# A change to a kernel

A Trainium2 kernel in Tile. Each change is traced through the code before it is run; then its result is given, and at the end why.

## The inputs

From the reference program:

~~~python
D_MODEL = 1024
BATCH = 1
SEQ = 256
DEPTH = 2
N_MIXERS = 2
POOL_WINDOWS = (2, 4, 8, 16)
POOL_GROUPS = len(POOL_WINDOWS)
POOL_GROUP_DIM = D_MODEL // POOL_GROUPS
N_HEADS = 16
N_KV_GROUPS = 4
HEADS_PER_GROUP = N_HEADS // N_KV_GROUPS
HEAD_DIM = D_MODEL // N_HEADS
Q_DIM = N_HEADS * HEAD_DIM
KV_DIM = N_KV_GROUPS * HEAD_DIM
N_BRANCHES = 3
IN_PROJ_DIM = Q_DIM + 2 * N_BRANCHES * KV_DIM + N_BRANCHES * N_HEADS
CMP_STRIDE = 16
CMP_BLOCK = 2 * CMP_STRIDE
CMP_HIDDEN = 2 * HEAD_DIM
SEL_BLOCK = 64
SEL_TOP_N = 16
WINDOW = 512
Q_BLOCK = 64
FORCE_BONUS = 1.0e3
NEG_INF = -1.0e30
ROPE_THETA = 10000.0
ATTN_SCALE = HEAD_DIM ** -0.5
D_FF = 2816
N_EXPERTS = 8
TOP_K = 2
D_FF_EXPERT = 3584
LN_EPS = 1e-5
ALPHA = (2 * DEPTH) ** 0.25
BETA = (8 * DEPTH) ** -0.25
kernel_name = "hybrid_pool_nsa_moe_deepnorm"
_drawn_inputs = setup_inputs
def setup_inputs(seed: int = 0) -> dict:
    key = jax.random.key(seed)
    keys = iter(jax.random.split(key, 32))
    nrm = lambda shape, s: jax.random.normal(next(keys), shape, jnp.float32) * s
    na = (DEPTH + 1) // 2
    nb = DEPTH // 2
    return {
        "x": nrm((BATCH, SEQ, D_MODEL), 1.0),
        "ln_g": 1.0 + nrm((DEPTH, 2, D_MODEL), 0.05),
        "ln_b": nrm((DEPTH, 2, D_MODEL), 0.02),
        "pool_w": nrm((na, POOL_GROUPS, POOL_GROUP_DIM, POOL_GROUP_DIM), BETA * POOL_GROUP_DIM ** -0.5),
        "pool_scale": 1.0 + nrm((na, D_MODEL), 0.1),
        "nsa_w_in": nrm((nb, D_MODEL, IN_PROJ_DIM), D_MODEL ** -0.5),
        "nsa_pe_k": nrm((nb, CMP_BLOCK, HEAD_DIM), 0.1),
        "nsa_w1_k": nrm((nb, CMP_BLOCK * HEAD_DIM, CMP_HIDDEN), (CMP_BLOCK * HEAD_DIM) ** -0.5),
        "nsa_w2_k": nrm((nb, CMP_HIDDEN, HEAD_DIM), CMP_HIDDEN ** -0.5),
        "nsa_pe_v": nrm((nb, CMP_BLOCK, HEAD_DIM), 0.1),
        "nsa_w1_v": nrm((nb, CMP_BLOCK * HEAD_DIM, CMP_HIDDEN), (CMP_BLOCK * HEAD_DIM) ** -0.5),
        "nsa_w2_v": nrm((nb, CMP_HIDDEN, HEAD_DIM), CMP_HIDDEN ** -0.5),
        "nsa_w_out": nrm((nb, Q_DIM, D_MODEL), BETA * Q_DIM ** -0.5),
        "ffn_w_gu": nrm((na, D_MODEL, 2 * D_FF), D_MODEL ** -0.5),
        "ffn_w_down": nrm((na, D_FF, D_MODEL), BETA * D_FF ** -0.5),
        "moe_router": nrm((nb, D_MODEL, N_EXPERTS), D_MODEL ** -0.5),
        "moe_w_gu": nrm((nb, N_EXPERTS, D_MODEL, 2 * D_FF_EXPERT), D_MODEL ** -0.5),
        "moe_w_down": nrm((nb, N_EXPERTS, D_FF_EXPERT, D_MODEL), BETA * D_FF_EXPERT ** -0.5),
    }
def setup_inputs(seed=0):
    import zlib
    import numpy as np
    out = dict(_drawn_inputs(seed))
    spreads = {}
    factors = {'nsa_pe_k': 23.788, 'nsa_pe_v': 4.115}
    for name, (base, spread) in spreads.items():
        noise = np.random.default_rng([zlib.crc32(name.encode()), seed]).standard_normal(out[name].shape)
        drawn = base * np.exp(spread * noise) if base else spread * noise
        out[name] = __import__('jax').numpy.asarray(drawn.astype(out[name].dtype))
    for name, factor in factors.items():
        out[name] = (out[name] * factor).astype(out[name].dtype)
    return out
~~~

## The kernel

This version passes the check below. Parts that the changes do not touch are left out, as marked.

~~~python
import math
from contextlib import ExitStack
import numpy as np
import concourse.bass as bass
import concourse.tile as tile
from concourse import mybir
from concourse._compat import with_exitstack
F32 = mybir.dt.float32
F32R = mybir.dt.float32r
BF16 = mybir.dt.bfloat16
I32 = mybir.dt.int32
U32 = mybir.dt.uint32
# ... lines 13 to 15 left out
P = 128
T = 256
D = 1024
KC = 8
# ... lines 20 to 25 left out
HD = 64
NE = 8
FE = 3584
SMALL = 64
# ... lines 30 to 32 left out
ALPHA = 4.0 ** 0.25
# ... lines 34 to 37 left out
_COLS = {}
def _layout():
    at = 0
# ... lines 41 to 48 left out
def constants():
    c = np.zeros((P, _NCOL), np.float32)
    def put(name, a):
        at, n = _COLS[name]
# ... lines 53 to 79 left out
    for G in range(2):
# ... lines 81 to 89 left out
    A = np.zeros((P, 4, T), np.float32)
# ... lines 91 to 102 left out
class Units:
    def __init__(self, nc, hl):
        self.nc, self.hl = nc, hl
        self.specs, self.high, self.ready, self.kept, self.at = [], [], [], {}, 0
        self.once, self.raw, self.base = [], [], 0
    def add(self, src, n=2048, own=None, name=None, whole=False):
        self.specs.append((src, n, own, name, whole))
    def fetch(self, k=1):
        for _ in range(k):
# ... lines 112 to 133 left out
    def low(self, k=1, pool=False):
        for _ in range(k):
            if not self.high:
                return
            H, L, raw, n, name = self.high.pop(0)
            if L is not None:
                eng = self.nc.gpsimd if pool else self.nc.vector
                eng.tensor_sub(L[:, :n], raw[:, :n], H[:, :n].bitcast(F32))
            if name is None:
                self.ready.append((H, L))
            else:
                self.kept[name] = (H, L)
    def ahead(self, k=1, pool=False):
        for _ in range(k):
# ... lines 148 to 152 left out
    def take(self, name=None):
        return self.ready.pop(0) if name is None else self.kept.pop(name)
@with_exitstack
def hybrid_trunk(ctx: ExitStack, tc: tile.TileContext, a, out):
# ... lines 157 to 159 left out
    cp = ctx.enter_context(tc.tile_pool(name="cp", bufs=1))
    actp = ctx.enter_context(tc.tile_pool(name="actp", bufs=1))
    lnp = ctx.enter_context(tc.tile_pool(name="lnp", bufs=1))
    small = ctx.enter_context(tc.tile_pool(name="small", bufs=2))
    rp = ctx.enter_context(tc.tile_pool(name="rp", bufs=1))
# ... lines 165 to 167 left out
    W = Units(nc, front.enter_context(tc.tile_pool(name="hlp", bufs=3)))
    W.raw = [(rawp, "raw")]
    nkeep = _COLS["upper"][0]
    keep = cp.tile([P, nkeep], F32, name="keep")
    ncst = _COLS["pool0"][0] - nkeep
    cst = front.enter_context(tc.tile_pool(name="cstp", bufs=1)).tile([P, ncst], F32, name="cst")
    def C(name, rows=P):
        at, n = _COLS[name]
        return keep[:rows, at:at + n] if at < nkeep else cst[:rows, at - nkeep:at - nkeep + n]
    ident = C("ident")
    TS = [slice(t * P, (t + 1) * P) for t in range(2)]
    NS = [slice(n * 512, (n + 1) * 512) for n in range(2)]
# ... lines 180 to 233 left out
    def layer_norm(r, x, fs, gb, dst, i, after=None):
# ... lines 235 to 242 left out
    def transposed(src, t, q, H, L, bank, later=False):
# ... lines 244 to 249 left out
        def low():
            nc.vector.tensor_sub(L[:, 4 * q:4 * q + 4, TS[t]], v, hd.bitcast(F32))
# ... lines 252 to 254 left out
    ND = NFC // 2
    LAST = 4
# ... lines 257 to 291 left out
        for G in range(4):
# ... lines 293 to 303 left out
    with tc.tile_pool(name="psf", bufs=2, space=PSUM) as psf:
# ... lines 305 to 310 left out
        with tc.tile_pool(name="poolp", bufs=1) as pp:
            at = _COLS["pool0"][0]
# ... lines 313 to 368 left out
        with tc.tile_pool(name="ffnp", bufs=2) as fp:
# ... lines 370 to 411 left out
            ws = {i: W.take("dn" if i == ND - LAST else None) for i in range(ND - LAST, ND)}
# ... lines 413 to 454 left out
        npool = nsa.enter_context(tc.tile_pool(name="nsap", bufs=1))
        wp = nsa.enter_context(tc.tile_pool(name="nsaw", bufs=4, reuse_waits="tile"))
# ... lines 457 to 466 left out
        def rope(pu):
# ... lines 468 to 470 left out
            nc.vector.tensor_mul(t1.rearrange("p (t h d) -> p t h d", t=2, d=32),
                                 pu.rearrange("p (t h d) -> p t h d", t=2, d=32),
                                 cos[:, :, None, :].to_broadcast([P, 2, 8, 32]))
            sb = sin[:, :, None, :].to_broadcast([P, 2, 4, 32])
# ... lines 475 to 480 left out
        def keys_high(b, q3):
            tag = "p1" if b else "hl"
            kH = wp.tile([P, 8, 2, HD], F32R, tag=tag, name=f"kH{b}", bufs=2)
            nc.scalar.activation(kH, q3[:, :, None, :].to_broadcast([P, 8, 2, HD]), AF.Copy)
            return kH
        def keys_low(b, q3, kH):
            tag = "p1" if b else "hl"
            kL = wp.tile([P, 8, 2, HD], F32R, tag=tag, name=f"kL{b}", bufs=2)
            nc.vector.tensor_sub(kL, q3[:, :, None, :].to_broadcast([P, 8, 2, HD]), kH.bitcast(F32))
# ... lines 490 to 501 left out
        def queries_split(u, q3):
            hl = wp.tile([P, 8, 2, HD], F32R, tag="hl", name=f"hlq{u}", bufs=2)
            nc.scalar.activation(hl[:, :, 0, :], q3, AF.Copy)
            nc.vector.tensor_sub(hl[:, :, 1, :], q3, hl[:, :, 0, :].bitcast(F32))
            return hl
        def queries_flip(u, hl, tr):
            for t in range(2):
                pt = tr(f"qt{u}{t}")
                for i in range(4):
                    nc.tensor.transpose(pt[:, i * P:(i + 1) * P].bitcast(F32R),
                                        hl[:, 4 * t + i].rearrange("p s d -> p (s d)"), identR)
                dst = qT[u // 2][:, 4 * (u % 2):4 * (u % 2) + 4, TS[t]]
                nc.scalar.activation(dst, pt.rearrange("p (h n) -> p h n", h=4), AF.Copy)
        vv = npool.tile([P, 2, 2, NG, HD], F32, name="vv")
        def values_in(b, pu):
            nc.scalar.activation(vv[:, b].rearrange("p t g d -> p (t g d)"), pu, AF.Copy)
        def compress_in(s, pu):
            kd = wp.tile([P, 2, 4, 2, HD], F32, tag="hl", name=f"kd{s}", bufs=2)
            nc.scalar.activation(kd.rearrange("p t g s d -> p (t g) s d"),
                                 pu.rearrange("p (a d) -> p a d", d=HD)[:, :, None, :].to_broadcast([P, 8, 2, HD]),
# ... lines 522 to 531 left out
        gates = npool.tile([P, 2, NH, 3], F32, name="gates")
        WH, WL = (w[:, :384].rearrange("p (c n) -> p c n", c=KC) for w in W.take())
        pg = fbank("acc", "pgate")
        for c in range(KC):
            mm3(pg[:48, :T], WH[:, c, :], WL[:, c, :], xH[:, c, :], xL[:, c, :], c == 0, c == KC - 1)
# ... lines 537 to 542 left out
        hl = queries_split(0, q3)
        kL1 = keys_low(1, q3b, kH1)
        W.fetch(1)
        nc.scalar.activation(gT, pg[:48, :T], AF.Tanh, scale=0.5)
        w = W.take()
# ... lines 548 to 551 left out
        W.low(1)
        values_in(1, pu)
        queries_flip(0, hl, tr)
        W.fetch(1)
        w = W.take()
# ... lines 557 to 560 left out
        for t in range(2):
            nc.tensor.transpose(pg2[:, t * 48:(t + 1) * 48], gT[:, TS[t]], ident[:48, :48])
        keys_flip(1, 1, kL1, kTL, tr)
        nc.vector.tensor_scalar(gates.rearrange("p t h b -> p (t h b)"), pg2[:, :96], 0.5, 0.5,
                                op0=ALU.mult, op1=ALU.add)
        W.fetch(1)
        project(w, pu, 1)
        kd = {0: compress_in(0, pu)}
        W.low(1)
    psn = nsa.enter_context(tc.tile_pool(name="psn", bufs=1, space=PSUM, reuse_waits="tile"))
    def bank(tag, name):
        return psn.tile([P, 512], F32, tag=tag, name=name, bufs={"S": 3, "T": 2, "O": 2, "A": 1}[tag])
    def tr(name):
        return bank("T", name)
    def unit(name, tag="A"):
        w = W.take()
        pu = bank(tag, name)
# ... lines 578 to 581 left out
    kcX = npool.tile([P, NG, 2, 16], F32R, name="kcX")
    vbd = npool.tile([P, 2, 4, P], F32, name="vbd")
    pcT = npool.tile([P, 2, T], F32, name="pcT")
    for s in range(2):
        nc.gpsimd.memset(kcT[s][:, 512:], 0.0)
    def compress_flip(s):
        for t in range(2):
            pt = bank("T", f"kct{s}{t}")
            for g in range(4):
                nc.tensor.transpose(pt[:, g * P:(g + 1) * P], kd[s][:, t, g].rearrange("p s d -> p (s d)"), ident)
            src = pt.rearrange("p (g n s) -> p g n s", g=4, s=2)
            dst = kcT[s][:, :512].rearrange("p (g n) -> p g n", g=4)[:, :, t * 64:(t + 1) * 64]
            nc.scalar.copy(dst[0:64], src[0:64, :, :, 0])
            nc.vector.tensor_copy(dst[64:128], src[64:128, :, :, 1])
    h1 = {}
    stack = npool.tile([P, 64], F32, name="stack")
    even = npool.tile([P, 64], F32, name="even")
    nc.gpsimd.tensor_add(stack, ident[:, :64], ident[:, 64:])
# ... lines 600 to 606 stand in the diff
            r = slice(j % 2 * 64, j % 2 * 64 + 64)
            nc.tensor.matmul(ph[r, :P], win, w1[s][:, j, :], start=j < 2, stop=j > 13)
        for j in range(16):
            r = slice(j % 4 * 32, j % 4 * 32 + 32)
            nc.tensor.matmul(ph[r, P:2 * P], cw[:, s, j:j + 1].to_broadcast([P, 32]), w1[s][:, j, :],
                             start=j < 4, stop=j > 11)
        hs = wp.tile([P, 2 * P], F32, tag="e1", name=f"hs{s}")
        nc.scalar.copy(hs, ph[:, :2 * P])
        return ph, hs
    def silu_part(s, h):
        ph, hs = h
        nc.tensor.matmul(ph[:, 256:320], hs[:, :P], stack, start=True, stop=False)
        nc.tensor.matmul(ph[:, 256:320], hs[:, P:], even, start=False, stop=True)
        th = wp.tile([P, 64], F32, tag="e1", name=f"th{s}")
        nc.scalar.activation(th, ph[:, 256:320], AF.Tanh)
        return th
    def silu_rest(s, h, th):
        h1[s] = wp.tile([P, 64], F32, tag="e1", name=f"h1{s}")
        nc.vector.scalar_tensor_tensor(h1[s], th, 1.0, h[0][:, 256:320], op0=ALU.add, op1=ALU.mult)
    def silu(s, h):
        silu_rest(s, h, silu_part(s, h))
    def second(s):
        pk = bank("T" if s else "S", f"pkc{s}")
# ... lines 630 to 633 left out
    def ckeys(kc):
# ... lines 635 to 637 left out
        nc.vector.tensor_mul(t1, pv, C("ccos", 64)[:, None, :].to_broadcast([64, 2, 32]))
        for z in range(2):
            nc.vector.tensor_mul(t2[:, z, :], pv[:, 1 - z, :], C("csin", 64))
# ... lines 641 to 643 left out
        t1b = t1.rearrange("p s d -> p (s d)")[:, None, :].to_broadcast([64, 2, HD])
# ... lines 645 to 647 left out
    def ckeys_flip(kh):
        pt = bank("T", "pkcT")
# ... lines 650 to 653 left out
    def cvalues_spread(vc):
        rep = C("rep", 64).rearrange("p (G r) -> p G r", G=2)
        pr = bank("T", "prep")
        for G in range(2):
            nc.tensor.matmul(pr[:, G * 64:(G + 1) * 64], rep[:, G, :], vc, start=True, stop=True)
        for G in range(2):
            nc.vector.tensor_mul(vbd[:, G].rearrange("p c (s d) -> p (c s) d", s=2),
                                 pr[:, None, G * 64:(G + 1) * 64].to_broadcast([P, 8, HD]),
                                 C("bd")[:, :, None].to_broadcast([P, 8, HD]))
    def cscores(G):
        pc = bank("T", f"pc{G}")
# ... lines 665 to 669 left out
    def cmasked(G, pc):
        sc = wp.tile([P, 2, 8, 16], F32, tag="e1", name=f"sc{G}")
        s3 = sc.rearrange("p t h n -> p (t h) n")
        mk = C("maskc").rearrange("p (t n) -> p t n", t=2)[:, :, None, :].to_broadcast([P, 2, 8, 16])
        p4 = pc.rearrange("p (t h z n) -> p t h z n", t=2, z=2, n=16)
        nc.vector.tensor_add(sc, p4[:, :, :, 0, :], mk)
        nc.vector.tensor_add(sc, p4[:, :, :, 1, :], sc)
        return sc
    def cweights(G, sc):
        s3 = sc.rearrange("p t h n -> p (t h) n")
        mx = wp.tile([P, 16], F32, tag="e0", name=f"cmx{G}", bufs=12)
        nc.vector.reduce_max(mx, s3, axis=AX.X)
        nc.vector.tensor_sub(s3, s3, mx[:, :, None].to_broadcast([P, 16, 16]))
        nc.scalar.activation(sc, sc, AF.Exp, scale=SCALE)
    def cnormal(G, sc):
        s3 = sc.rearrange("p t h n -> p (t h) n")
# ... lines 686 to 689 left out
        nc.vector.tensor_mul(sm, sm, C("anyc")[:, :, None].to_broadcast([P, 2, 8]))
        nc.vector.tensor_mul(s3, s3, sm.rearrange("p t h -> p (t h)")[:, :, None].to_broadcast([P, 16, 16]))
    def cflip(G, sc):
        pt = bank("T", f"pct{G}")
        for t in range(2):
            nc.tensor.transpose(pt[:, TS[t]], sc[:, t].rearrange("p h n -> p (h n)"), ident)
        nc.vector.tensor_copy(pcT[:, G, :], pt[:, :T])
    st = {}
    def scores(k):
# ... lines 699 to 702 left out
        causal = causB[:, None, :].to_broadcast([P, 2, P])
        for part in range(3):
            s = z["s", part] = bank("S", f"s{k}{part}")
            K, q = (T, TS[1]) if part else (P, TS[0])
            for n, i in enumerate((j, j + 2) if part == 0 else (j + 2 * (part - 1),)):
# ... lines 708 to 712 left out
    def maxima(k, part):
        z = st[k]
        K = T if part else P
        at = slice(2 + 2 * part, 4 + 2 * part) if part else slice(0, 4)
        nc.vector.reduce_max(z["mx"][:, at], z["s", part].rearrange("p (h k) -> p h k", k=K), axis=AX.X)
        nc.vector.tensor_scalar(z["nm"][:, at], z["mx"][:, at], -SCALE, None, op0=ALU.mult)
# ... lines 719 to 726 left out
    def weigh(k):
# ... lines 728 to 734 left out
        for b in range(2):
            for n, p in ((0, "p0"), (4, "p1")):
                for i in range(2):
                    c = 2 * i + b
                    if b:
                        nc.scalar.mul(z[p][:, c, :], z[p][:, c, :], f[:, n + c:n + c + 1])
                    else:
                        nc.vector.tensor_scalar(z[p][:, c, :], z[p][:, c, :], f[:, n + c:n + c + 1], None, op0=ALU.mult)
    wx = actp.tile([P, 4, 512], F32, tag="x1", name="wx")
    wx2 = npool.tile([P, 2, 512], F32, name="wx2")
    nw = []
    def flip(k, part, eng):
        z = st[k]
        pt = bank("T", f"pt{k}{part}")
        if part < 2:
            for i in range(2):
                nc.tensor.transpose(pt[:, i * T:i * T + P], z["p0"][:, 2 * i + part, :], ident)
                nc.tensor.transpose(pt[:, i * T + P:(i + 1) * T], z["p1"][:, 2 * i + part, 0:P], ident)
        else:
            for b in range(2):
                for i in range(2):
                    nc.tensor.transpose(pt[:, (2 * b + i) * P:(2 * b + i + 1) * P], z["p1"][:, 2 * i + b, P:], ident)
# ... lines 757 to 764 left out
    def apply(g):
        po[g] = bank("O", f"po{g}")
# ... lines 767 to 776 left out
    def finish(g):
        if g == 0:
            for z in range(2):
                oo[z] = kp.tile([P, KC, T], F32R, tag=f"o{z}", name=f"o{'HL'[z]}")
        for ch in range(2):
            c = 2 * g + ch
            nc.tensor.matmul(po[g][:, ch * T:(ch + 1) * T], vbd[:, c // 4, c % 4, :], pcT[:, c // 4, :],
                             start=False, stop=ch == 1)
        ov = po[g].rearrange("p (c q) -> p c q", c=2)
        s = slice(2 * g, 2 * g + 2)
        nc.scalar.activation(oo[0][:, s, :], ov, AF.Copy)
        nc.vector.tensor_sub(oo[1][:, s, :], ov, oo[0][:, s, :].bitcast(F32))
    wt = []
    def wout(u, t, n):
        WH, WL = (z.rearrange("p (k n) -> p k n", k=2) for z in wt[u])
        for k in range(2):
# ... lines 793 to 799 stand in the diff
        weigh(k)
        if first is not None:
# ... lines 802 to 807 stand in the diff
            maxima(k + 1, 0)
        flip(k, 2, nc.scalar)
        if then is not None:
            then()
        if fetch:
            W.fetch(1)
        if more:
            exps(k + 1, 0)
            for part in (1, 2):
                maxima(k + 1, part)
                exps(k + 1, part)
        return between() if between is not None else None
    wgb = rp.tile([P, KC, 2, NE], F32, name="wgb")
    lsum = rp.tile([P, 2, NE], F32, name="lsum")
    gbc = wp.tile([P, 2, KC], F32, tag="e1", name="gbc")
    ones = rp.tile([P, 1], F32, name="ones")
    wr = wp.tile([P, KC, NE], F32, tag="e1", name="wr")
    nc.gpsimd.dma_start(gbc, a["ln_col"])
    nc.gpsimd.dma_start(wr, a["moe_router"].rearrange("p (c e) -> p c e", e=NE))
# ... lines 827 to 836 stand in the diff
    scores(0)
    for part in range(3):
        maxima(0, part)
        exps(0, part)
    pu = unit("pq1")
    W.low(1)
    W.fetch(1)
    hl = queries_split(1, rope(pu))
# ... lines 845 to 851 stand in the diff
        W.low(1)
        return unit("pq2")
    pu = step(1, first=lambda: silu(0, ph), between=first_step)
    kh = ckeys(second(0))
    def second_step():
        ckeys_flip(kh)
        hl = queries_split(2, rope(pu))
        W.low(1)
        return hl
    hl = step(2, between=second_step)
    ph = hidden(1)
    sc = cmasked(0, cscores(0))
    half = silu_part(1, ph)
    queries_flip(2, hl, tr)
    def third_step():
        w = W.take()
        pu = bank("A", "pq3")
        project(w, pu, 0)
        kv = second(1)
        project(w, pu, 1)
# ... lines 872 to 888 stand in the diff
    wout(0, 0, 0)
    router_sums()
    queries_flip(3, hl, tr)
    wt.append(W.take())
# ... lines 893 to 902 stand in the diff
    for u in range(2):
        wout(u, 0, 1)
    def last_step():
        for n in range(2):
# ... lines 907 to 913 stand in the diff
    for u in range(2):
        wout(u, 1, 1)
    for n in range(2):
        W.fetch(1)
        W.low(1, pool=True)
    comb = rp.tile([P, 2, NE], F32, name="comb")
    slot = rp.tile([P, 2, NE], F32, name="slot")
    flag = rp.tile([P, 1], I32, name="flag")
    most = rp.tile([P, 1], F32, name="most")
# ... lines 923 to 927 left out
    combP = rp.tile([P, 2, NE], F32, name="combP")
# ... lines 929 to 936 left out
    x3 = actp.tile([P, 2, D], F32, tag="x1", name="x3")
    xT = kp.tile([P, KC, T], F32, tag="kTL", name="x3T")
    pl = [bank("O", f"plog{t}") for t in range(2)]
    norm = [Norm(x3[:, t, :], x2[:, t, :], [acc[t, 0], acc[t, 1]], gb, x3[:, t, :], f"2{t}") for t in range(2)]
    def router_flip(t, q):
        pt = bank("T", f"rt{t}{q}")
        for j in range(4):
            c = 4 * q + j
            nc.tensor.transpose(pt[:, j * P:(j + 1) * P], x3[:, t, c * P:(c + 1) * P], ident)
        nc.scalar.copy(xT[:, 4 * q:4 * q + 4, TS[t]], pt.rearrange("p (c n) -> p c n", n=P))
    def products(t, q):
        for c in range(4 * q, 4 * q + 4):
            nc.tensor.matmul(pl[t][:, :NE], xT[:, c, TS[t]], wgb[:, c, 0, :], start=c == 0, stop=c == KC - 1)
    def route(t):
        l = lo[:, t, :]
        return [
            lambda: nc.vector.scalar_tensor_tensor(l, lsum[:, 0, :], norm[t].mv[:, 0:1], pl[t][:, :NE],
                                                   op0=ALU.mult, op1=ALU.add),
            lambda: nc.vector.scalar_tensor_tensor(l, l, norm[t].rstd, lsum[:, 1, :], op0=ALU.mult, op1=ALU.add),
# ... lines 956 to 958 left out
            lambda: nc.vector.tensor_tensor(oh[:, t], C("iota8")[:, None, :].to_broadcast([P, 2, NE]),
                                            fi[:, t, :, None].to_broadcast([P, 2, NE]), op=ALU.is_equal),
            lambda: nc.vector.tensor_add(sel[:, t, :], oh[:, t, 0, :], oh[:, t, 1, :])]
    xsH = actp.tile([P, 2, D], F32R, tag="xTH", name="xsH")
    xsL = actp.tile([P, 2, D], F32R, tag="xTL", name="xsL")
# ... lines 964 to 968 left out
    for q in range(2):
        router_flip(0, q)
    norm[0].scale({3: lambda: norm[0].centre(0), 6: lambda: norm[0].centre(1)})
    wout(3, 1, 0)
    norm[1].half(0)
    products(0, 0)
    wout(2, 1, 1)
    products(0, 1)
    router_flip(1, 0)
# ... lines 978 to 984 stand in the diff
        z()
    norm[1].half(1)
# ... lines 987 to 992 stand in the diff
        nc.scalar.activation(xsH[:, 1, NS[h]], x3[:, 1, NS[h]], AF.Copy)
    mids = [lambda: halves(0), None, None, lambda: halves(1), None, None, None]
    for z, m in zip(route(1), mids):
        z()
        if m is not None:
            m()
    pr = bank("S", "prank")
    nc.tensor.matmul(pr[:, 0:8], upB, sel[:, 0, :], start=True, stop=True)
    nc.tensor.matmul(pr[:, 8:16], onesB, sel[:, 0, :], start=True, stop=False)
# ... lines 1002 to 1004 left out
    nc.vector.scalar_tensor_tensor(slot.rearrange("p t e -> p (t e)"), sel.rearrange("p t e -> p (t e)"), -BIG,
                                   pr[:, 0:16], op0=ALU.mult, op1=ALU.add)
    nc.vector.tensor_copy(cnt, pr[:, 16:24])
    W.low(1, pool=True)
# ... lines 1009 to 1011 left out
    def psum(tag, name):
        return ps.tile([P, 512], F32, tag=tag, name=name, bufs={"A": 4, "B": 2, "C": 2}[tag])
    experts = ctx.enter_context(ExitStack())
    def pool(name, n=1):
        return experts.enter_context(tc.tile_pool(name=name, bufs=n, reuse_waits="tile"))
# ... lines 1017 to 1021 left out
    W.once = r(m1) + r(m1b, 2) + r(m2, 3) + [(mh[k], "raw") for k in (2, 5, 1, 4, 0, 3)] + r(m1c, 2) + r(m1x) + [(actp, "x")] + \
        r(lnp, tag="ln") + r(rawp, 4)
    W.raw = [z for z in W.once if z[1] != "x"]
    W.base = W.at
    def onehot(p):
        dd = dp.tile([P, ncst], F32R, tag="moed", name=f"dd{p}")[:, :640].rearrange("p (t s) -> p t s", t=2)
        for t in range(2):
            if p + 1 < NE:
                of = slotP[:, t, p + 1:p + 2] if p else slot[:, t, 0:1]
                nc.vector.tensor_scalar(dd[:, t, :192], C("iotaE"), of, None, op0=ALU.is_equal)
            if p:
                nc.vector.tensor_scalar(dd[:, t, 192:].rearrange("p (k s) -> p k s", k=2),
                                        C("iota")[:, None, :SMALL].to_broadcast([P, 2, SMALL]), slotP[:, t, p:p + 1],
                                        None, op0=ALU.is_equal)
        return dd
    def gather(p, dd, xe, cs, tag="C"):
        pt = psum(tag, f"ga{p}{cs[0]}")
        lo, hi = (96, 192) if p == 0 else (96, 256) if p + 1 < NE else (192, 256)
        n = hi - lo
        for j, c in enumerate(cs):
            for z, xs in enumerate((xsH, xsL)):
                for t in range(2):
                    nc.tensor.matmul(pt[:, j * n:(j + 1) * n], xs[:, t, c * P:(c + 1) * P], dd[:, t, lo:hi],
                                     start=t + z == 0, stop=t + z == 2)
        v = pt[:, :len(cs) * n].rearrange("p (c n) -> p c n", n=n)
        at = slice(cs[0], cs[-1] + 1)
        if p + 1 < NE:
            nc.scalar.activation(xe[0][:, at, :], v[:, :, :CAP], AF.Copy)
        if p:
            nc.vector.tensor_copy(xe[1][:, at, :], v[:, :, n - SMALL:])
    def slots(p):
        return [mp.tile([P, KC, n], F32, tag=f"xe{n}", name=f"xe{n}_{p}") for n in (CAP, SMALL)]
    def back(p, dd):
        dt_ = mp.tile([P, 3, 2, P], F32R, tag="dt", name=f"dt{p}", bufs=2)
        for ks in ((0, 1), (2,)):
            if ks == (2,) if p == 0 else ks != (2,) and p + 1 == NE:
                continue
            pt = psum("C", f"dt{p}{ks[0]}")
            for k in ks:
                for t in range(2):
                    i = k - ks[0]
                    nc.tensor.transpose(pt[:, (2 * i + t) * P:(2 * i + t + 1) * P].bitcast(F32R),
                                        dd[:, t, (0, 64, 192)[k]:(128, 192, 320)[k]], identR)
            n = 2 * P * len(ks)
            nc.scalar.activation(dt_.rearrange("p k t n -> p (k t n)")[:, 2 * P * ks[0]:2 * P * ks[0] + n], pt[:, :n],
                                 AF.Copy)
        return dt_
# ... lines 1069 to 1079 stand in the diff
        nc.vector.tensor_scalar(w2[:, :, 0], w2[:, :, 1], 1.0, None, op0=ALU.add)
        nc.vector.reciprocal(w2[:, :, 0], w2[:, :, 0])
        nc.vector.tensor_mul(w2[:, :, 1], w2[:, :, 1], w2[:, :, 0])
        for t in range(2):
            nc.vector.tensor_scalar(comb[:, t, :], oh[:, t, 0, :], w2[:, t, 0:1], None, op0=ALU.mult)
            nc.vector.scalar_tensor_tensor(comb[:, t, :], oh[:, t, 1, :], w2[:, t, 1:2], comb[:, t, :],
                                           op0=ALU.mult, op1=ALU.add)
    def order():
        key = part[:, 0, 0, :]
        nc.vector.scalar_tensor_tensor(key, cnt, 8.0, C("iota8"), op0=ALU.mult, op1=ALU.add)
        nc.vector.memset(key[:, 0:1], -1.0)
        nc.vector.tensor_tensor(perm, key[:, None, :].to_broadcast([P, NE, NE]),
                                key[:, :, None].to_broadcast([P, NE, NE]), op=ALU.is_lt)
        nc.vector.reduce_sum(rank, perm, axis=AX.X)
        nc.vector.tensor_scalar(key, rank, 5.0, -7.0, op0=ALU.is_ge, op1=ALU.mult)
        nc.vector.scalar_tensor_tensor(rank, rank, 2.0, key, op0=ALU.mult, op1=ALU.add)
        nc.vector.tensor_tensor(perm, rank[:, None, :].to_broadcast([P, NE, NE]),
                                C("places")[:, :, None].to_broadcast([P, NE, NE]), op=ALU.is_equal)
        nc.vector.tensor_mul(part[:, 0], perm, C("iota8")[:, None, :].to_broadcast([P, NE, NE]))
        nc.vector.reduce_sum(rank, part[:, 0], axis=AX.X)
        nc.vector.tensor_copy(orderI, rank)
    def placed():
        for src, dst in ((slot, slotP), (comb, combP)):
            for t in range(2):
                nc.vector.tensor_mul(part[:, t], perm, src[:, t, None, :].to_broadcast([P, NE, NE]))
            nc.vector.reduce_sum(dst.rearrange("p t e -> p (t e)"), part.rearrange("p t k e -> p (t k) e"), axis=AX.X)
        nc.vector.tensor_mul(part[:, 0], perm, cnt[:, None, :].to_broadcast([P, NE, NE]))
        nc.vector.reduce_sum(rank, part[:, 0], axis=AX.X)
        nc.vector.tensor_sub(rank, rank, C("caps"))
        nc.vector.reduce_max(most, rank, axis=AX.X)
        nc.vector.tensor_scalar(flag, most, 0.0, None, op0=ALU.max)
# ... lines 1111 to 1121 stand in the diff
        px = None if p % 2 else psum("A", f"m{p}{G}x")
        def main(w, c, at):
            xs = xe[1][:, c, :] if p % 2 else xe[0][:, c, EXT:]
            for b in range(nb):
                for g in range(2):
                    i = (nb + b if g == 0 else b) * 512 + at
                    nc.tensor.matmul(pa[b][g * SMALL:(g + 1) * SMALL, :], xs, w[:, i:i + 512],
                                     start=c == 0, stop=c == KC - 1)
        def rest(w, c, at):
            n = 256 * nb
            for k in range(4):
# ... lines 1133 to 1147 stand in the diff
            nc.scalar.activation(s, pa[b][SMALL:, :], AF.Silu)
            nc.vector.tensor_mul(s, s, pa[b][:SMALL, :])
        if px is not None:
            s = h[SMALL:, :256 * nb]
            nc.scalar.activation(s, px[:SMALL, :256 * nb], AF.Silu)
            nc.vector.tensor_mul(s, s, px[SMALL:, :256 * nb])
        step()
        return h
    def flip_e(p, G, h):
        nj = 8 if G < 3 else 4
        hT = mp.tile([P, 8, CAP], F32, tag="hT", name=f"hT{p}{G}", bufs=2)
        pt = psum("C", f"fl{p}{G}")
        for j in range(nj):
            nc.tensor.transpose(pt[:, j * SMALL:(j + 1) * SMALL], h[:SMALL, j * P:(j + 1) * P], ident[:SMALL, :SMALL])
        nc.scalar.copy(hT[:, :nj, EXT:], pt[:, :nj * SMALL].rearrange("p (c n) -> p c n", n=SMALL))
        if p % 2 == 0:
            pt = psum("C", f"fx{p}{G}")
            for j in range(nj // 2):
                nc.tensor.transpose(pt[:, j * SMALL:(j + 1) * SMALL], h[SMALL:, j * P:(j + 1) * P],
                                    ident[SMALL:, SMALL:])
            nc.vector.tensor_copy(hT[:, :nj, :EXT].rearrange("p (b j) n -> p j b n", b=2),
                                  pt[:, :nj * EXT].rearrange("p (j b n) -> p j b n", b=2, n=EXT))
        return hT
    def down_e(p, G, hT, pd):
        last = p == NE - 1 and G == 3
        def main(w, j, at):
            for n in range(2):
                nc.tensor.matmul(pd[0][n * SMALL:(n + 1) * SMALL, :], hT[:, j, EXT:], w[:, at + n * 512:at + (n + 1) * 512],
                                 start=G == 0 and j == 0, stop=G == 3 and j == 3)
        def rest(w, j, at):
            for n in range(2):
# ... lines 1179 to 1191 stand in the diff
            froms = [(slice(0, P), 0, pd[0])]
        else:
            lower, upper = slice(0, SMALL), slice(SMALL, P)
            froms = [(lower, 0, pd[0]), (upper, 0, pd[1]), (lower, 1, pd[1]), (upper, 1, pd[0])]
# ... lines 1196 to 1212 stand in the diff
            turn = p % 2 == 0 and p + 1 < NE
            h = gate_up_e(p, G, xe)
            if turn and G == 2:
                def prepare(p=p):
                    nxt["dd"] = onehot(p + 1)
                fill.append(prepare)
            if turn and G == 3:
                nxt["xe"] = slots(p + 1)
                for cs in (range(3), range(3, 6), range(6, 8)):
                    fill.append(lambda cs=cs, p=p: gather(p + 1, nxt["dd"], nxt["xe"], cs, "A"))
            hT = {}
            if (p, G) == (NE - 1, 3):
                fill += [lambda: None, lambda p=p, G=G, h=h, hT=hT: hT.update(z=flip_e(p, G, h))]
            more = late() if late is not None else []
            while fill and p + G:
                fill.pop(0)()
            if turn and G == 3:
                nxt["dt"] = back(p + 1, nxt["dd"])
            if (p, G) == (0, 0):
                dt_ = back(0, dd)
                fill.append(lambda p=p, G=G, h=h, hT=hT: hT.update(z=flip_e(p, G, h)))
            elif (p, G) != (NE - 1, 3):
                hT["z"] = flip_e(p, G, h)
            if more:
                fill += [lambda: None] + more
            if G == 0:
                pd = [psum("B", f"pd{p}{n}") for n in range(1 if p % 2 else 2)]
            def late(p=p, G=G, hT=hT, pd=pd, dt_=dt_):
                down_e(p, G, hT["z"], pd)
                return combine(p, pd, dt_) if G == 3 and p + 1 < NE else []
        if turn:
            xe, dt_ = nxt["xe"], nxt["dt"]
    gb = ln_load(3, nc.sync)
    late()
    last = [Norm(yacc[:, t, :], None, None, None, yacc[:, t, :], f"3{t}") for t in range(2)]
    y = actp.tile([P, 2, D], F32, tag="x", name="ylast")
    nc.scalar.copy(y[:, 0, :512], pd[0])
    for t in range(2):
        for n in range(2):
            pt = psum("A", f"cb{NE - 1}{t}{n}")
            r = slice(n * SMALL, (n + 1) * SMALL)
            nc.tensor.matmul(pt, dt_[r, 2, t, :].bitcast(F32), y[r, 0, :512], start=True, stop=True)
            if t and not n:
                nc.scalar.mul(y[:, 1, NS[n]], pt, combP[:, t, NE - 1:NE])
                nc.gpsimd.tensor_add(yacc[:, t, NS[n]], yacc[:, t, NS[n]], y[:, 1, NS[n]])
            else:
                nc.vector.scalar_tensor_tensor(yacc[:, t, NS[n]], pt, combP[:, t, NE - 1:NE], yacc[:, t, NS[n]],
                                               op0=ALU.mult, op1=ALU.add)
                last[t].half(n)
    last[1].half(0)
    experts.close()
    most_reg = nc.values_load(flag[0:1, 0:1], min_val=0, max_val=T)
    with tc.If(most_reg > 0):
        with tc.tile_pool(name="ovp", bufs=1) as op_, tc.tile_pool(name="oraw", bufs=4) as oraw:
            combO = op_.tile([P, 2, NE], F32, name="combO")
            nc.vector.tensor_copy(combO[:, :, 0:1], comb[:, :, 0:1])
            nc.vector.tensor_copy(combO[:, :, 1:], combP[:, :, 1:])
            nc.vector.tensor_copy(slotP[:, :, 0:1], slot[:, :, 0:1])
            for e, first in [(e, f) for e in range(NE) for f in ((SMALL,) if e % 2 else (CAP, CAP + P))]:
                dd = op_.tile([P, 2, P], F32R, tag="dd", name=f"odd{e}{first}")
                dt_ = op_.tile([P, 2, P], F32, tag="dt", name=f"odt{e}{first}")
                xe = op_.tile([P, KC, P], F32, tag="xe", name=f"oxe{e}{first}")
                pt = psum("C", f"odt{e}{first}")
                for t in range(2):
                    nc.vector.tensor_scalar(dd[:, t, :], C("iota"), float(first),
                                            slotP[:, t, e:e + 1], op0=ALU.add, op1=ALU.is_equal)
                    nc.tensor.transpose(pt[:, t * P:(t + 1) * P].bitcast(F32R), dd[:, t, :], identR)
                nc.vector.tensor_copy(dt_.rearrange("p t n -> p (t n)"), pt[:, :2 * P])
                for q in range(2):
                    pt = psum("C", f"oga{e}{first}{q}")
                    for j in range(4):
                        c = 4 * q + j
                        for t in range(2):
                            for z, xs in enumerate((xsH, xsL)):
                                nc.tensor.matmul(pt[:, j * P:(j + 1) * P], xs[:, t, c * P:(c + 1) * P], dd[:, t, :],
                                                 start=t == 0 and z == 0, stop=t == 1 and z == 1)
                    nc.vector.tensor_copy(xe[:, 4 * q:4 * q + 4, :], pt.rearrange("p (c n) -> p c n", n=P))
                pd = [psum("B", f"opd{e}{first}{n}") for n in range(2)]
                for G in range(4):
                    nb, nu = (2, 8) if G < 3 else (1, 4)
                    pa = [psum("A", f"om{e}{first}{G}{b}") for b in range(2 * nb)]
                    for u in range(nu):
                        w = oraw.tile([P, 2048], F32, tag="raw", name=f"ow{e}{first}{G}{u}")
                        nc.sync.dma_start(w, of_expert("moe_gu", e, 8 * G + u)())
                        for k in range(8 // nu):
                            c = u * (8 // nu) + k
                            for b in range(2 * nb):
                                nc.tensor.matmul(pa[b], xe[:, c, :], w[:, k * 1024 + b * 512:k * 1024 + (b + 1) * 512],
                                                 start=c == 0, stop=c == KC - 1)
                    h = op_.tile([P, 1024], F32, tag="h", name=f"oh{e}{first}{G}")
# ... lines 1303 to 1306 left out
                    for q in range(nb):
                        pt = psum("C", f"ofl{e}{first}{G}{q}")
                        for j in range(4):
                            nc.tensor.transpose(pt[:, j * P:(j + 1) * P],
                                                h[:, (4 * q + j) * P:(4 * q + j + 1) * P], ident)
                        nc.vector.tensor_copy(hT[:, 4 * q:4 * q + 4, :], pt.rearrange("p (c n) -> p c n", n=P))
                    for u in range(2 * nb):
                        w = oraw.tile([P, 2048], F32, tag="raw", name=f"owd{e}{first}{G}{u}")
# ... lines 1315 to 1320 left out
                y = op_.tile([P, D], F32, tag="y", name=f"oy{e}{first}")
                for n in range(2):
                    nc.vector.tensor_copy(y[:, n * 512:(n + 1) * 512], pd[n])
                for t in range(2):
                    for n in range(2):
                        s = slice(n * 512, (n + 1) * 512)
                        pt = psum("C", f"ocb{e}{first}{t}{n}")
                        nc.tensor.matmul(pt, dt_[:, t, :], y[:, s], start=True, stop=True)
                        nc.vector.scalar_tensor_tensor(yacc[:, t, s], pt, combO[:, t, e:e + 1], yacc[:, t, s],
                                                       op0=ALU.mult, op1=ALU.add)
                for t in range(2):
                    for n in range(2):
                        last[t].half(n)
    for n in last:
        n.gb = gb
    last[0].scale(dict(enumerate(last[1].steps())))
    minus = small.tile([P, 1], F32, tag="v", name="minus")
    nc.vector.scalar_tensor_tensor(minus, last[0].mv[:, 0:1], -1.0, last[0].rstd, op0=ALU.mult, op1=ALU.mult)
    for h, s in enumerate(NS):
        nc.scalar.activation(yacc[:, 0, s], yacc[:, 0, s], AF.Identity, bias=minus, scale=last[0].rstd)
        nc.gpsimd.tensor_mul(yacc[:, 0, s], yacc[:, 0, s], gb[0][:, s])
# ... lines 1342 to 1370 left out
    for G in range(3):
# ... lines 1372 to 1389 left out
~~~

## The check

Each version is built for the chip and then run in the instruction-level simulator with its race detector on. The run must end, and the outputs must be finite and agree with the reference within bounds. A version can fail by a data race, a semaphore race, a deadlock, NaN or inf, wrong values, a read of memory that it has not written, or a refusal by the build. The simulator fills memory that was never written with NaN and refuses most reads of bytes that still belong to an earlier tile. Tile gives a tile its slot at its first write; tiles of one tag take their slots in the order in which the code first writes them, while other ready work may be reordered; a deadlock over slots is found when the kernel is built.

## Change 1, to the kernel above

~~~diff
--- before.py
+++ after.py
@@ -600,7 +600,7 @@
     nc.gpsimd.tensor_scalar(stack, stack, 0.5, None, op0=ALU.mult)
     nc.gpsimd.memset(even, 1.0 / 64)
     def hidden(s):
-        ph = bank("A", f"ph{s}")
+        ph = bank("O", f"ph{s}")
         k = kcT[s]
         for j in range(16):
             win = bass.AP(tensor=k.tensor, offset=k.offset + j, ap=[list(k.ap[0]), [8, 64]])
@@ -793,7 +793,7 @@
             c = 2 * u + k
             mm3(acc[t, n], oo[0][:, c, TS[t]], oo[1][:, c, TS[t]], WH[:, k, NS[n]], WL[:, k, NS[n]],
                 c == 0, c == KC - 1)
-    def step(k, fetch=True, first=None, then=None, between=None):
+    def step(k, fetch=True, first=None, then=None, between=None, ends=()):
         more = k + 1 < 8
         if more:
             scores(k + 1)
@@ -802,6 +802,8 @@
             first()
         if k and k % 2 == 0:
             apply(k // 2 - 1)
+        for g in ends:
+            finish(g)
         flip(k, 0, nc.vector)
         flip(k, 1, nc.scalar)
         if more:
@@ -827,10 +829,14 @@
     nc.gpsimd.memset(ones, 1.0)
     for z in range(2):
         nc.gpsimd.tensor_mul(wgb[:, :, z, :], wr, gbc[:, z, :, None].to_broadcast([P, KC, NE]))
+    wgs = npool.tile([P, 4, 2, NE], F32, name="wgs")
+    nc.gpsimd.tensor_add(wgs, wgb[:, :4], wgb[:, 4:])
+    for k in (2, 1):
+        nc.gpsimd.tensor_add(wgs[:, :k], wgs[:, :k], wgs[:, k:2 * k])
     def router_sums():
         pt = bank("T", "lsum")
-        for c in range(KC):
-            nc.tensor.matmul(pt[:, :2 * NE], ones.to_broadcast([P, P]), wgb[:, c].rearrange("p z e -> p (z e)"), start=c == 0, stop=c == KC - 1)
+        nc.tensor.matmul(pt[:, :2 * NE], ones.to_broadcast([P, P]), wgs[:, 0].rearrange("p z e -> p (z e)"),
+                         start=True, stop=True)
         nc.vector.tensor_scalar(lsum[:, 0, :], pt[:, :NE], -1.0, None, op0=ALU.mult)
         nc.vector.tensor_copy(lsum[:, 1, :], pt[:, NE:2 * NE])
     acc = {}
@@ -845,7 +851,7 @@
     compress_flip(0)
     pu = unit("pvc", "O")
     kd[1] = compress_in(1, pu)
-    step(0, False, between=lambda: [W.low(1), compress_flip(1)])
+    step(0, False, between=lambda: [compress_flip(1), W.low(1)])
     queries_flip(1, hl, tr)
     ph = hidden(0)
     def first_step():
@@ -872,17 +878,15 @@
         cnormal(0, sc)
         cflip(0, sc)
         cvalues_spread(kv)
-        W.low(1, pool=True)
+        W.low(1)
         return pu
     pu = step(3, first=lambda: silu_rest(1, ph, half), then=lambda: cweights(0, sc), between=third_step)
     def fourth_step():
         hl = queries_split(3, rope(pu))
-        W.low(1, pool=True)
+        W.low(1)
         W.fetch(1)
         return hl
-    hl = step(4, between=fourth_step)
-    for g in range(2):
-        finish(g)
+    hl = step(4, between=fourth_step, ends=(0, 1))
     gb = ln_load(2, nc.gpsimd)
     wt.append(W.take())
     acc[0, 0] = bank("A", "out00")
@@ -893,10 +897,10 @@
     def fifth_step():
         wout(1, 0, 0)
         sc = cmasked(1, cscores(1))
-        W.low(1, pool=True)
+        W.low(1)
         return sc
     sc = step(5, False, between=fifth_step)
-    step(6, False, then=lambda: cweights(1, sc))
+    step(6, False, then=lambda: cweights(1, sc), ends=(2,))
     wt.append(W.take())
     wt.append(W.take("wo3"))
     acc[0, 1] = bank("S", "out01")
@@ -907,7 +911,6 @@
             acc[1, n] = bank("S", f"out1{n}")
         for u in range(2):
             wout(u, 1, 0)
-        finish(2)
     step(7, False, lambda: cnormal(1, sc), lambda: cflip(1, sc), last_step)
     apply(3)
     finish(3)
@@ -978,7 +981,6 @@
     for h in range(2):
         norm[0].final(h)
         nc.scalar.activation(xsH[:, 0, NS[h]], x3[:, 0, NS[h]], AF.Copy)
-    nc.gpsimd.tensor_sub(xsL[:, 0, :], x3[:, 0, :], xsH[:, 0, :].bitcast(F32))
     wout(3, 1, 1)
     products(1, 0)
     for z in route(0):
@@ -987,6 +989,9 @@
     router_flip(1, 1)
     W.fetch(2)
     products(1, 1)
+    idle = bank("T", "idle")
+    for _ in range(8):
+        nc.tensor.matmul(idle[:, :256], ident, keep[:, :256], start=True, stop=True)
     norm[1].scale({3: lambda: norm[1].centre(0), 6: lambda: norm[1].centre(1)})
     def halves(h):
         norm[1].final(h)
@@ -1069,11 +1074,10 @@
     dd = onehot(0)
     xe = slots(0)
     for h in range(2):
-        nc.vector.tensor_sub(xsL[:, 1, NS[h]], x3[:, 1, NS[h]], xsH[:, 1, NS[h]].bitcast(F32))
-    gather(0, dd, xe, range(4))
+        for t in range(2):
+            nc.vector.tensor_sub(xsL[:, t, NS[h]], x3[:, t, NS[h]], xsH[:, t, NS[h]].bitcast(F32))
+        gather(0, dd, xe, range(4 * h, 4 * h + 4))
     yacc = x3
-    for t in range(2):
-        nc.gpsimd.tensor_scalar(yacc[:, t, :], x3[:, t, :], ALPHA, None, op0=ALU.mult)
     nc.vector.tensor_sub(w2[:, :, 1], m8[:, :, 1], m8[:, :, 0])
     nc.scalar.activation(w2[:, :, 1], w2[:, :, 1], AF.Exp)
     def weights():
@@ -1111,11 +1115,19 @@
     def table():
         nc.scalar.activation(small.tile([P, 1], F32, tag="v", name="table2"), ident[:, :1], AF.Silu)
     nxt = {}
-    fill = [lambda: gather(0, dd, xe, range(4, 8)), table, weights, order, placed]
+    def scaled():
+        for t in range(2):
+            nc.scalar.mul(yacc[:, t, :], x3[:, t, :], ALPHA)
+    fill = [table, weights, order, placed, scaled]
     def step():
         W.ahead()
         if fill:
             fill.pop(0)()
+    def runs(p, i, each, n, main, rest):
+        ws = [W.take()[0] for _ in range(len(each) // n)]
+        for part_ in (main,) if p % 2 else (rest, main) if i % 2 else (main, rest):
+            for k, (c, at) in enumerate(each):
+                part_(ws[k // n], c, at)
     def gate_up_e(p, G, xe):
         nb, nu = (2, 8) if G < 3 else (1, 4)
         pa = [psum("A", f"m{p}{G}{b}") for b in range(nb)]
@@ -1133,15 +1145,13 @@
                 i = at + k * n
                 nc.tensor.matmul(px[k * EXT:(k + 1) * EXT, :n], xe[0][:, c, :EXT], w[:, i:i + n],
                                  start=c == 0, stop=c == KC - 1)
-        for u in range(nu):
-            w = W.take()[0]
-            cs = [(u * (8 // nu) + k, k * 1024) for k in range(8 // nu)]
-            parts = (main,) if p % 2 else (rest, main) if u % 2 else (main, rest)
-            for part_ in parts:
-                for c, at in cs:
-                    part_(w, c, at)
-            if u < nu - 1:
-                step()
+        k = 1 if p % 2 else 2
+        for u in range(0, nu, k):
+            runs(p, u // k, [(c, at) for v in range(u, u + k) for c, at in
+                             [(v * (8 // nu) + i, i * 1024) for i in range(8 // nu)]], 8 // nu, main, rest)
+            for v in range(u, u + k):
+                if v < nu - 1:
+                    step()
         h = mp.tile([P, 1024], F32, tag="h", name=f"h{p}{G}")
         for b in range(nb):
             s = h[:SMALL, b * 512:(b + 1) * 512]
@@ -1179,13 +1189,16 @@
                 k = 2 * (1 - n) + j % 2
                 nc.tensor.matmul(pd[1][k * EXT:(k + 1) * EXT, :], hT[:, j, :EXT], w[:, at + n * 512:at + (n + 1) * 512],
                                  start=G == 0 and j < 2, stop=G == 3 and j > 1)
-        for i, ks in enumerate(((0, 1), (2,), (3,)) if last else ((2 * u, 2 * u + 1) for u in range(4 if G < 3 else 2))):
-            w = W.take()[0]
-            parts = (main,) if p % 2 else (rest, main) if i % 2 else (main, rest)
-            for part_ in parts:
-                for k, j in enumerate(ks):
-                    part_(w, j, k * 1024)
-            step()
+        if last:
+            groups = [[(0, 0), (1, 1024)], [(2, 0)], [(3, 0)]]
+        else:
+            k = 2 if p % 2 else 4
+            groups = [[(j, j % 2 * 1024) for j in range(i, i + k)] for i in range(0, 8 if G < 3 else 4, k)]
+        for i, each in enumerate(groups):
+            n = min(2, len(each))
+            runs(p, i, each, n, main, rest)
+            for _ in range(len(each) // n):
+                step()
     def combine(p, pd, dt_):
         y = actp.tile([P, 2, 2, 512], F32R, tag="x", name=f"y{p}")
         if p % 2:
@@ -1196,17 +1209,19 @@
         for r, n, b in froms:
             nc.scalar.activation(y[r, 0, n, :], b[r, :], AF.Copy)
             nc.vector.tensor_sub(y[r, 1, n, :], b[r, :], y[r, 0, n, :].bitcast(F32))
-        def piece(t, n):
-            pt = psum("C", f"cb{p}{t}{n}")
+        def piece(t, ns):
+            pts = [psum("C", f"cb{p}{t}{n}") for n in ns]
             for z in range(2):
-                if p % 2:
-                    r = slice(n * SMALL, (n + 1) * SMALL)
-                    nc.tensor.matmul(pt, dt_[r, 2, t, :], y[r, z, 0, :], start=z == 0, stop=z == 1)
-                else:
-                    nc.tensor.matmul(pt, dt_[:, n, t, :], y[:, z, n, :], start=z == 0, stop=z == 1)
-            nc.vector.scalar_tensor_tensor(yacc[:, t, NS[n]], pt, (combP if p else comb)[:, t, p:p + 1],
-                                           yacc[:, t, NS[n]], op0=ALU.mult, op1=ALU.add)
-        return [lambda t=t, n=n: piece(t, n) for t in range(2) for n in range(2)]
+                for n, pt in zip(ns, pts):
+                    if p % 2:
+                        r = slice(n * SMALL, (n + 1) * SMALL)
+                        nc.tensor.matmul(pt, dt_[r, 2, t, :], y[r, z, 0, :], start=z == 0, stop=z == 1)
+                    else:
+                        nc.tensor.matmul(pt, dt_[:, n, t, :], y[:, z, n, :], start=z == 0, stop=z == 1)
+            for n, pt in zip(ns, pts):
+                nc.vector.scalar_tensor_tensor(yacc[:, t, NS[n]], pt, (combP if p else comb)[:, t, p:p + 1],
+                                               yacc[:, t, NS[n]], op0=ALU.mult, op1=ALU.add)
+        return [lambda t=t, ns=ns: piece(t, ns) for t in range(2) for ns in (((0, 1),) if p % 2 else ((0,), (1,)))]
     late = None
     for p in range(NE):
         for G in range(4):
~~~

### Trace

1. The diff in order, without judgement.
- `hidden`: PSUM tag of `ph` goes from "A" (1 slot) to "O" (2 slots).
- `step`: new `ends`; `finish(g)` runs after `apply` and before `flip`.
- `wgs`: new SBUF tile [P,4,2,8] F32; `router_sums` becomes one matmul.
- `step(0)`: `compress_flip(1)` and `W.low(1)` swap order.
- Several `W.low(1, pool=True)` move from GpSimd to VectorE.
- `finish(0)` and `finish(1)` move into step 4; `finish(2)` moves from `last_step` into step 6.
- The low part of `xsL` moves to VectorE; eight matmuls write a new "T" bank `idle`.
- First gather is split by `h`; the ALPHA scaling becomes a `fill` entry on ScalarE.
- `runs` takes several weight units at once in gate/up and down.
- `piece` handles one or two PSUM "C" banks.

2. Does the new "O" sequence run out of slots? First writes run: pvc, ph0, po0 (step 2, `apply(k // 2 - 1)` with k=2), ph1 (after step 2), po1 (step 4), po2 (step 6), po3, plog0, plog1. The slots are two.
- po0 takes pvc's slot, freed by `kd[1] = compress_in(1, pu)`.
- ph1 takes ph0's slot; ph0's last reader is `silu(0, ph)`, `first` of step 1.
- po1 takes ph1's slot; its last reader is `silu_rest(1, ph, half)`, `first` of step 3.
- po2 needs po0 released, and `finish(0)` in step 4 precedes it.
Each release precedes the next request in code order, so no cycle arises here.

3. Does `hidden` keep correct accumulation in the new bank? The bank is still a full [P,512] F32 tile. The row and column slices and start flags are untouched. Only the tag changed.

4. Does `finish(0)`, `finish(1)` in step 4 read finished operands? `finish(g)` uses `c = 2 * g + ch`, with `vbd[:, c // 4, c % 4, :]` and `pcT[:, c // 4, :]`. For g=0, c is 0 and 1; for g=1, c is 2 and 3; index `c // 4` is 0 throughout. `third_step` runs `cflip(0, sc)`, which writes `pcT[:, 0, :]`, and `cvalues_spread(kv)`, which writes `vbd` for both G. That is step 3, before step 4. `po[1]` is created by `apply(1)` in step 4, just ahead of `for g in ends`. These two calls close.

5. Does `finish(2)` in step 6 read finished operands? For g=2, c is 4 and 5, so `c // 4` is 1. The matmul is `nc.tensor.matmul(po[g][..], vbd[:, c // 4, c % 4, :], pcT[:, c // 4, :], ...)`, so it reads `pcT[:, 1, :]`.
`vbd[:, 1]` was written in step 3 by the loop `for G in range(2)`. `po[2]` comes from `apply(2)` in the same step 6.
The only printed writer of `pcT` is `nc.vector.tensor_copy(pcT[:, G, :], pt[:, :T])` in `cflip`. With G=1 it is called in `step(7, False, lambda: cnormal(1, sc), lambda: cflip(1, sc), last_step)`, as `then` of step 7.
The G=1 chain runs: `cmasked(1, ...)` in `fifth_step`; `cweights(1, sc)` as `then` of step 6; `cnormal(1, sc)` as `first` of step 7; `cflip(1, sc)` as `then` of step 7. In step 6 even `cweights` comes after `ends`, since `then()` follows `flip(k, 2, ...)`.
Before the change `finish(2)` stood in `last_step`, the `between` of step 7, and `return between()` comes after `then()`, so `cflip(1)` preceded it.

6. Can Tile's ordering rescue step 5? Dependencies follow tracing order: the later write in `cflip(1)` becomes a write-after-read against the matmul, which holds the write back until the read is done. Reordering of ready work cannot put that write first. The read therefore always comes before the data. It is also no data race, since the two accesses are ordered, in the wrong direction.
Could some other write cover those bytes? `pcT` is one `npool` tile without a shared tag, with its slot taken at `cflip(0)`, which writes only index 0. The memsets printed nearby touch `kcT[s][:, 512:]` and `even`, not `pcT`. Lines left out are not seen to name it. So 256 F32 columns, 1 KiB per partition, are read with nothing written in them under this tile: either NaN fill or bytes of a tile from an earlier pool. The failure is certain on every schedule.

7. `wgs`: the first add gives four pair sums; k=2 folds `wgs[:, 2:4]` into `[:, :2]`; k=1 folds `[:, 1:2]` into `[:, :1]`. Index 0 holds all eight chunks. GpSimd works on SBUF only here. Each core reads its own partitions, so the stale-byte warning of the Trainium skill's "GPSIMD Engine Reference" about another core's partitions does not bite. Growth is 256 bytes per partition. The single matmul with `start=True, stop=True` sums over partitions as the chain did.

8. `idle`: it reads `ident` and `keep[:, :256]`, both in `keep` or `cst`, and writes one "T" bank of two slots. No reader follows, so release depends only on its own matmuls. Whether `keep` has at least 256 columns is in left-out lines; nothing printed contradicts it.

9. `xsL` and gather: for h=0 the subtractions fill columns 0 to 511 for both t, and `range(0, 4)` reads chunks 0 to 3, the same columns. For h=1 the same holds with 512 to 1023. `slots(0)` is written per half by `at`. This closes.

10. `scaled`: it rewrites `x3` in place after the last `xsL` subtraction in code order. `fill` has five entries; p=0, G=0 makes seven steps in the loop plus one at the end of `gate_up_e`, so it is drained before the first `combine`, which comes from `late` of G=3. `weights` and `placed` also precede that `combine`.

11. `runs`: for even p, G<3, u takes 0, 2, 4, 6; two units are taken and four (c, at) pairs are built: u=0 gives (0,0), (1,1024), (2,0), (3,1024), and u=6 ends with (7,1024). `ws[k // n]` with n=2 picks the right unit. G=3 has n=4 and nu=4. Odd p keeps one unit at a time. In `down_e`, `last` gives n=2, 1, 1, matching the old three takes. Start flags still fall on the first write per region: `j < 2` in the first group, `c == 0` for the main and rest parts. The depth of `ready` depends on `ahead`, whose body is left out.

12. `piece`: for odd p two "C" banks are first written in order, and "C" has two slots. Each bank receives z=0 with start and z=1 with stop, and both are read at the end. This closes. The `W.low(1, pool=True)` changes only replace GpSimd by VectorE in an SBUF subtraction.

13. Weighing: the slot order, `wgs`, gather and `runs` show no fault in printed lines. Step 5 stands and is certain: `finish(2)` in step 6 consumes `pcT[:, 1, :]` one step before `cflip(1)` writes it. The first event should be the refused or NaN-filled read of unwritten bytes by that TensorE matmul, ahead of any output carrying NaN. The forecast is a failure by an unwritten read, with NaN as the nearest alternative label.

Verdict before the run: it reads memory that it has not written, or goes out of bounds (chance of passing: 2 in 100).

### Result

The version read memory that it had not written, or went out of bounds.

~~~text
RuntimeError: Attempt to read data for sbuf tensor pcT_2527 (id: 258) accessed memory that's potentially conflicting with
  - hL10_1735 (line 401, id: 181)
~~~

## Trying a fix

Step 5 found it: the refused read of `pcT_2527` (id 258) is `finish(2)` in step 6 taking `pcT[:, 1, :]`. Those bytes still belong to `hL10_1735` (line 401, id 181). `finish(2)` must follow `cflip(1, sc)`, so it returns to `last_step`; `ends` in step 7 would still precede that flip.

~~~diff
--- before.py
+++ after.py
@@ -901,5 +901,5 @@
         return sc
     sc = step(5, False, between=fifth_step)
-    step(6, False, then=lambda: cweights(1, sc), ends=(2,))
+    step(6, False, then=lambda: cweights(1, sc))
     wt.append(W.take())
     wt.append(W.take("wo3"))
@@ -912,4 +912,5 @@
         for u in range(2):
             wout(u, 1, 0)
+        finish(2)
     step(7, False, lambda: cnormal(1, sc), lambda: cflip(1, sc), last_step)
     apply(3)
~~~

In step 7 `cflip(1, sc)` is `then` and `last_step` runs after it, so `pcT[:, 1, :]` is written before the matmul. `po3` takes the slot of `po1`, finished in step 4, and `plog0` that of `po2`, finished before it. The remaining risk is a second fault hidden by the early stop, in `idle`, `runs`, `scaled` or the paired "C" banks; their printed lines look sound. Chance of passing: 88 in 100.

The patched version passed the check.

The run confirms that `pcT[:, 1, :]` is now written before `finish(2)` reads it, and the check met no second fault; the patched version was not run on a chip. The patch cures the order. It gives up only the early `finish(2)` of step 6; `finish(0)` and `finish(1)` stay in step 4, where their half of `pcT` is ready, and no other printed place needs mending. The change's other hunks passed together, so none is proven alone.

## Why change 1 failed

The deciding rule, from the section on the check above, is that the simulator refuses most reads of bytes that still belong to an earlier tile, this matmul's read of `pcT[:, 1, :]` among them. Before the change, the place of `finish(2)` in `last_step`, called after `then()`, protected the read. By the code a chip would be harmed too: the matmul would add products of stale bytes to `po[2]`. Not run.

The trace in hindsight. The forecast of the failure was right, and steps 5 and 6 decided it. Step 6 left NaN fill or an earlier tile open; the message settles an earlier tile.

Step 11 is false in its numbers. It says of G<3 "two units are taken and four (c, at) pairs", with "(1,1024)" and "n=2". The two units are right, but nu is 8 there, so `8 // nu` is 1 and two pairs are built: u=0 gives (0,0), (1,0), u=6 gives (6,0), (7,0), and n is 1. "G=3 has n=4" should be n=2; the four pairs belong to even p there, at u=0 and again at u=2, two per unit. `ws[k // n]` still picks the right unit. Steps 8 and 11 left `keep`'s width and the body of `ahead` to left-out lines; the patched version passed with both as they are.

To carry over. When a call that consumes a tile is moved to an earlier pipeline step, expand its index for the moved argument and find the step that writes that very slice; a neighbour such as `finish(0)` or `finish(1)` being safe says nothing of `finish(2)`.
